# A change to a kernel

A Trainium2 kernel in Tile for eight cores. Each change is traced through the code before it is run; then its result is given, and at the end why.

## The inputs

From the reference program:

~~~python
D_MODEL = 1024
BATCH = 1
SEQ = 1024
DEPTH = 2
GRID_W = 64
CTX_LEN = 256
BLOCK = 128
RNN_WIDTH = D_MODEL
RNN_HEADS = RNN_WIDTH // 128
RNN_HEAD_DIM = RNN_WIDTH // RNN_HEADS
CONV_W = 4
CONV_LEFT = CONV_W // 2
LRU_C = 8.0
CMLP_WIDTH = D_MODEL // 2
CMLP_GROUPS = 4
CHUNK = 128
HEAD_DIM = 64
C_Q_HEADS = D_MODEL // (2 * HEAD_DIM)
C_KV_HEADS = C_Q_HEADS // 4
D_Q_HEADS = D_MODEL // (2 * HEAD_DIM)
D_KV_HEADS = D_Q_HEADS // 4
WINDOW = 128
ROPE_THETA = 10000.0
NEG_INF = -1e30
FFN_HIDDEN = -(-8 * D_MODEL // (3 * 256)) * 256
EVEN_SPLITS = (RNN_WIDTH, RNN_WIDTH, CMLP_WIDTH, CMLP_WIDTH)
EVEN_IN = sum(EVEN_SPLITS)
EVEN_MIX = RNN_WIDTH + CMLP_WIDTH
Q_SPLITS = (C_Q_HEADS * HEAD_DIM, D_Q_HEADS * HEAD_DIM)
KV_SPLITS = (C_KV_HEADS * HEAD_DIM, C_KV_HEADS * HEAD_DIM, D_KV_HEADS * HEAD_DIM, D_KV_HEADS * HEAD_DIM)
Q_COLS = sum(Q_SPLITS)
ODD_SPLITS = Q_SPLITS + KV_SPLITS
ODD_IN = sum(ODD_SPLITS)
ODD_MIX = Q_COLS
~~~

The reference program's inputs, by name, type and shape, before any split over the cores:

~~~text
x: bfloat16 [1, 1024, 1024]
c: bfloat16 [1, 1024]
ctx: bfloat16 [1, 256, 1024]
c_ctx: bfloat16 [1024]
ada_w: bfloat16 [2, 1024, 6144]
ada_b: bfloat16 [2, 6144]
ln1_g: bfloat16 [2, 1024]
ln1_b: bfloat16 [2, 1024]
ln2_g: bfloat16 [2, 1024]
ln2_b: bfloat16 [2, 1024]
ffn_w_in: bfloat16 [2, 1024, 5632]
ffn_w_out: bfloat16 [2, 2816, 1024]
ev_w_in: bfloat16 [1, 1024, 3072]
ev_w_out: bfloat16 [1, 1536, 1024]
rg_conv_w: bfloat16 [1, 4, 1024]
rg_conv_b: bfloat16 [1, 1024]
rg_gate_w: bfloat16 [1, 2, 2, 8, 128, 128]
rg_gate_b: bfloat16 [1, 2, 2, 1024]
rg_lambda: bfloat16 [1, 2, 1024]
cm_w_s: bfloat16 [1, 4, 128, 128]
cm_b_s: bfloat16 [1, 4, 128]
od_w_in: bfloat16 [1, 1024, 1536]
od_w_out: bfloat16 [1, 1024, 1024]
qn_g: bfloat16 [1, 64]
kn_g: bfloat16 [1, 64]
sink: bfloat16 [1, 8]
~~~

## The kernel

This version passes the check below. Parts that the changes do not touch are left out, as marked.

~~~python
import numpy as np
import ml_dtypes
import concourse.bass as bass
import concourse.tile as tile
from concourse import mybir
F32 = mybir.dt.float32
BF = mybir.dt.bfloat16
ACT = mybir.ActivationFunctionType
ALU = mybir.AluOpType
AX = mybir.AxisListType
GROUPS = [list(range(8))]
ALL = ("core_a", "core_b", "hbm")
ALPHA = float((2.0 * 2) ** 0.25)
EPS = 1e-6
NEG = -1e30
NF = 22
def input_shard_spec():
    return {
        "rg_conv_w": (None, None, ALL),
        "rg_conv_b": (None, ALL),
        "rg_gate_w": (None, None, None, ALL, None, None),
        "rg_gate_b": (None, None, None, ALL),
        "rg_lambda": (None, None, ALL),
    }
def _rope_tables():
    nf = 16
    row = np.repeat(np.arange(16, dtype=np.float32), 64)
    col = np.tile(np.arange(64, dtype=np.float32), 16)
    inv = (10000.0 ** (-np.arange(nf, dtype=np.float32) / nf)).astype(np.float32)
    ang = np.stack([row[:, None] * inv, col[:, None] * inv], axis=1).astype(np.float32)
    c, s = np.cos(ang), np.sin(ang)
    ct = np.stack([c, c], axis=2).reshape(1024, 64)
    st = np.stack([-s, s], axis=2).reshape(1024, 64)
    return np.concatenate([ct, st], axis=1).astype(np.float32)
def kernel(tc, ins, outs):
    nc = tc.nc
    PE, DVE, AC, PO, SP = nc.tensor, nc.vector, nc.scalar, nc.gpsimd, nc.sync
    pid = nc.partition_id()
    out = outs[0]
    rope_d = nc.inline_tensor(_rope_tables(), name="rope_tab")
    ident_d = nc.inline_tensor(np.eye(128).astype(ml_dtypes.bfloat16), name="ident_tab")
    identf_d = nc.inline_tensor(np.eye(16).astype(np.float32), name="identf_tab")
    q_i = np.arange(128)[:, None]
    k_i = np.arange(128)[None, :]
    mk = np.zeros((8, 128, 3, 128), np.float32)
    for c in range(8):
        mk[c, :, 0, :] = np.where(k_i >= q_i, 0.0, NEG) if c > 0 else NEG
        mk[c, :, 2, :] = np.where(k_i <= q_i, 0.0, NEG) if c < 7 else NEG
    mask_d = nc.inline_tensor(mk.astype(ml_dtypes.bfloat16), name="mask_tab")
    smat = np.where((np.arange(128)[:, None] % 32) == (np.arange(128)[None, :] % 32), 0.25, 0.0)
    smat_d = nc.inline_tensor(smat.astype(np.float32), name="smat_tab")
    x, ctx = ins["x"], ins["ctx"]
    ada_w, ada_b = ins["ada_w"], ins["ada_b"]
    evw, odw = ins["ev_w_in"], ins["od_w_in"]
    import contextlib
    stack = contextlib.ExitStack()
    with stack:
        P = stack.enter_context(tc.sbuf_pool(name="persist", bufs=1))
        W = stack.enter_context(tc.sbuf_pool(name="wts", bufs=8))
        LN = stack.enter_context(tc.sbuf_pool(name="lnr", bufs=4))
        XP = stack.enter_context(tc.sbuf_pool(name="xp", bufs=2))
        Z1 = stack.enter_context(tc.sbuf_pool(name="z1", bufs=1))
        Z = stack.enter_context(tc.sbuf_pool(name="zpool", bufs=1))
        psA = stack.enter_context(tc.psum_pool(name="psA", bufs=4))
        psY = stack.enter_context(tc.psum_pool(name="psY", bufs=2))
        psT = stack.enter_context(tc.psum_pool(name="psT", bufs=2))
        def pa(name="pa"):
            return psA.tile([128, 512], F32, name=name, tag="pa")
        def pt(dt=BF, name="pt"):
            return psT.tile([128, 1024 if dt == BF else 512], dt, name=name, tag="pt")
        def w8(shape, name):
            return W.tile(shape, BF, name=name, tag="w8")
        crow = P.tile([16, 128], BF, name="crow")
        SP.dma_start(out=crow[0:8, :], in_=ins["c"][0, :].rearrange("(k p) -> k p", p=128))
        SP.dma_start(out=crow[8:16, :], in_=ins["c_ctx"][:].rearrange("(k p) -> k p", p=128))
        ident = P.tile([128, 128], BF, name="ident")
        AC.dma_start(out=ident[:], in_=ident_d[:, :])
        identf = P.tile([16, 16], F32, name="identf")
        AC.dma_start(out=identf[:], in_=identf_d[:, :])
        ada1 = w8([128, 8, 256], "ada1")
        SP.dma_start(out=ada1[:], in_=ada_w[0, :, bass.ds(pid * 256, 256)].rearrange("(k p) c -> p k c", p=128))
        M0P = tc.sbuf_pool(name="mix0", bufs=1)
        M0 = M0P.__enter__()
        adab16 = M0.tile([2, 1536], BF, name="adab16")
        AC.dma_start(out=adab16[:, 0:256], in_=ada_b[0:1, bass.ds(pid * 256, 256)].to_broadcast([2, 256]))
        xt_c = w8([128, 2, 1024], "xt_c")
        SP.dma_start(out=xt_c[:], in_=ctx[0].rearrange("(t p) d -> p t d", p=128))
        xt_l = []
        for i in range(2):
            t = w8([128, 4, 1024], "xt_l")
            SP.dma_start(out=t[:], in_=x[0, i * 512:(i + 1) * 512, :].rearrange("(t p) d -> p t d", p=128))
            xt_l.append(t)
        wxg = w8([128, 8, 256], "wxg")
        SP.dma_start(out=wxg[:, :, 128:256], in_=evw[0, :, bass.ds(pid * 128 + 1024, 128)].rearrange("(k p) c -> p k c", p=128))
        SP.dma_start(out=wxg[:, :, 0:128], in_=evw[0, :, bass.ds(pid * 128, 128)].rearrange("(k p) c -> p k c", p=128))
        prow = P.tile([11, 128], BF, name="prow")
        AC.dma_start(out=prow[0:4, :], in_=ins["rg_conv_w"][0])
        AC.dma_start(out=prow[4:5, :], in_=ins["rg_conv_b"][:, :])
        AC.dma_start(out=prow[5:9, :], in_=ins["rg_gate_b"][0].rearrange("a b c -> (a b) c"))
        AC.dma_start(out=prow[9:11, :], in_=ins["rg_lambda"][0])
        gw = P.tile([128, 4, 128], BF, name="gw")
        AC.dma_start(out=gw[:], in_=ins["rg_gate_w"][0, :, :, 0].rearrange("a b i j -> i (a b) j"))
        lnrow = P.tile([48, 128], BF, name="lnrow")
        for n, (nm, l) in enumerate((("ln1_g", 0), ("ln1_b", 0), ("ln2_g", 0), ("ln2_b", 0), ("ln1_g", 1), ("ln1_b", 1))):
            PO.dma_start(out=lnrow[n * 8:(n + 1) * 8, :], in_=ins[nm][l].rearrange("(k p) -> k p", p=128))
        wuv = []
        for i in range(2):
            t = w8([128, 8, 512], "wuv")
            SP.dma_start(out=t[:], in_=evw[0, :, 2048 + 512 * i:2560 + 512 * i].rearrange("(k p) c -> p k c", p=128))
            wuv.append(t)
        wu, wv = wuv
        wug = w8([128, 8, 128], "wug")
        grp = pid % 4
        chk = pid // 4
        SP.dma_start(out=wug[:], in_=evw[0, :, bass.ds(grp * 128 + 2048, 128)].rearrange("(k p) c -> p k c", p=128))
        wsr = P.tile([128, 5, 128], BF, name="wsr")
        SP.dma_start(out=wsr[:, 0:4, :], in_=ins["cm_w_s"][0].rearrange("g p q -> p g q"))
        SP.dma_start(out=wsr[:, 4:5, :], in_=ins["cm_w_s"][0, bass.ds(grp, 1)].rearrange("g p q -> p g q"))
        bsr = P.tile([1, 5, 128], BF, name="bsr")
        SP.dma_start(out=bsr[0:1, 0:4, :], in_=ins["cm_b_s"][0:1])
        SP.dma_start(out=bsr[0:1, 4:5, :], in_=ins["cm_b_s"][0:1, bass.ds(grp, 1)])
        ada2 = w8([128, 8, 512], "ada2")
        SP.dma_start(out=ada2[:], in_=ada_w[0, :, bass.ds(pid * 512 + 2048, 512)].rearrange("(k p) c -> p k c", p=128))
        ada3 = []
        for i in range(2):
            t = w8([128, 8, 384], "ada3")
            SP.dma_start(out=t[:], in_=ada_w[1, :, bass.ds(pid * 768 + 384 * i, 384)].rearrange("(k p) c -> p k c", p=128))
            ada3.append(t)
        PO.dma_start(out=adab16[:, 256:768], in_=ada_b[0:1, bass.ds(pid * 512 + 2048, 512)].to_broadcast([2, 512]))
        PO.dma_start(out=adab16[:, 768:1536], in_=ada_b[1:2, bass.ds(pid * 768, 768)].to_broadcast([2, 768]))
        xo = P.tile([128, 1024], BF, name="xo")
        SP.dma_start(out=xo[:], in_=x[0, bass.ds(pid * 128, 128), :])
        co = P.tile([128, 2, 128], BF, name="co")
        for q in range(4):
            AC.dma_start(out=co[32 * q:32 * q + 32], in_=ctx[0, bass.ds(pid * 32, 32), :].rearrange("t (h q c) -> q t h c", h=2, q=4)[q])
        evo = []
        for i in range(3):
            t = w8([128, 4, 1024], "evo")
            SP.dma_start(out=t[:], in_=ins["ev_w_out"][0, i * 512:(i + 1) * 512, :].rearrange("(k p) c -> p k c", p=128))
            evo.append(t)
        smat_t = P.tile([128, 128], F32, name="smat_t")
        PO.dma_start(out=smat_t[:], in_=smat_d[:, :])
        epst = P.tile([128, 1], F32, name="epst")
        DVE.memset(epst[:], EPS)
        ones_r = P.tile([1, 128], BF, name="ones_r")
        DVE.memset(ones_r[:], 1.0)
        scrow = P.tile([16, 128], BF, name="scrow")
        AC.activation(scrow[:], crow[:], ACT.Silu)
        tps = pt()
        PE.transpose(tps[:, 0:16], scrow[:], ident[0:16, 0:16])
        sT = P.tile([128, 2, 8], BF, name="sT")
        DVE.tensor_copy(sT[:].rearrange("p a b -> p (a b)"), tps[:, 0:16])
# ... lines 153 to 155 left out
        arow1 = P.tile([2, 256], F32, name="arow1")
        DVE.tensor_tensor(arow1[:], aps[0:2, 0:256], adab16[:, 0:256], ALU.add)
        ag1 = P.tile([16, 256], F32, name="ag1")
        with tc.collective(replica_groups=GROUPS, shared_outs=[ag1[:]], sems=1) as cc:
            inc = cc.remote_dma_broadcast_einops(ag1[:], arow1[:], remote_sem=cc.sems[0], repeat="R p c -> S (R p) c")
            cc.wait_inc(cc.sems[0], inc, acquire=[ag1[:]])
        MBP = tc.sbuf_pool(name="mixb", bufs=11)
        MB = MBP.__enter__()
        xT = M0.tile([128, 8, 1280], BF, name="xT")
# ... lines 165 to 177 left out
        prm = P.tile([128, 11], F32, name="prm")
# ... lines 179 to 181 left out
        lnT = P.tile([128, 6, 8], F32, name="lnT")
        DVE.tensor_copy(lnT[:].rearrange("p a b -> p (a b)"), tps[:, 0:48])
        lam = prm[:, 9:11]
        sp1 = P.tile([128, 2], F32, name="sp1")
        AC.activation(sp1[:], lam, ACT.Abs)
        sp2 = P.tile([128, 2], F32, name="sp2")
        AC.activation(sp2[:], sp1[:], ACT.Exp, scale=-1.0)
        sp3 = P.tile([128, 2], F32, name="sp3")
        AC.activation(sp3[:], sp2[:], ACT.Ln, bias=1.0)
        sp4 = P.tile([128, 2], F32, name="sp4")
        DVE.tensor_scalar(sp4[:], lam, -1.0, 0.0, ALU.mult, ALU.max)
        kp = P.tile([128, 2], F32, name="kp")
        DVE.tensor_tensor(kp[:], sp3[:], sp4[:], ALU.add)
        DVE.tensor_scalar(kp[:], kp[:], 8.0, None, ALU.mult)
        kn = P.tile([128, 2], F32, name="kn")
        DVE.tensor_scalar(kn[:], kp[:], -1.0, None, ALU.mult)
        dg = P.tile([128, 4, 128], BF, name="dg")
        for j in range(4):
            DVE.tensor_scalar(dg[:, j, :], ident[:], prm[:, j:j + 1], None, ALU.mult)
        wsT = P.tile([128, 5, 128], BF, name="wsT")
# ... lines 202 to 208 left out
        m1 = P.tile([128, 2, 16], F32, name="m1")
        DVE.tensor_copy(m1[:].rearrange("p v (r j) -> p v r j", j=2), mps[:, 0:32].rearrange("p (j r v) -> p v r j", j=2, v=2))
        m1s = P.tile([128, 2, 8], F32, name="m1s")
# ... lines 212 to 215 left out
        aoT = M0.tile([128, 8, 128], BF, name="aoT")
        DVE.tensor_copy(aoT[:], xT[:, :, bass.ds(pid * 128 + 256, 128)])
        acT = M0.tile([128, 8, 128], BF, name="acT")
        DVE.tensor_copy(acT[:], xT[:, :, bass.ds(chk * 128, 128)])
        SEG = ((0, 256), (256, 512), (768, 512))
        xrp = MB.tile([128, 1286], BF, name="xrp", tag="b")
        for c0, c1 in ((0, 2), (258, 261), (1285, 1286)):
            DVE.memset(xrp[:, c0:c1], 0.0)
        PADO = (2, 261, 773)
# ... lines 225 to 230 left out
        xc = MB.tile([128, 1280], BF, name="xc", tag="b")
# ... lines 232 to 239 left out
        for d in range(2):
            rg = MB.tile([128, 1280], BF, name=f"rg{d}", tag="b")
            ig = MB.tile([128, 1280], BF, name=f"ig{d}", tag="b")
# ... lines 243 to 247 left out
            th = MB.tile([128, 1280], BF, name=f"th{d}", tag="b")
# ... lines 249 to 251 left out
        gg = MB.tile([128, 1280], BF, name="gg", tag="b")
# ... lines 253 to 271 left out
        uT = M0.tile([128, 512], BF, name="uT")
        AC.activation(uT[:], ups[:], ACT.Gelu_apprx_tanh)
        vg = M0.tile([128, 512], F32, name="vg")
        AC.activation(vg[:], vps[:], ACT.Gelu_apprx_tanh)
        vcg = M0.tile([128, 512], F32, name="vcg")
        AC.activation(vcg[:], vcps[:], ACT.Gelu_apprx_tanh)
        ucT = M0.tile([128, 128], BF, name="ucT")
        AC.activation(ucT[:], ucps[:, 0:128], ACT.Gelu_apprx_tanh)
        for d in range(2):
            rg, ig, th = sgs[d]
            aa = M0.tile([128, 1280], F32, name=f"aa{d}")
            AC.activation(aa[:], rg[:], ACT.Exp, scale=kn[:, d:d + 1])
            a2 = MB.tile([128, 1280], BF, name=f"a2{d}", tag="b")
# ... lines 285 to 287 left out
        def stats(dst, src_list, nm):
            st = M0.tile([128, len(src_list), 6], F32, name=nm + "s")
            for i, s_ in enumerate(src_list):
                DVE.bn_stats(st[:, i, :], s_)
            DVE.bn_aggr(dst, st[:].rearrange("p a b -> p (a b)"))
        mvv = M0.tile([128, 2, 2], F32, name="mvv")
        stats(mvv[:, 0, :], [vg[:]], "bv")
        stats(mvv[:, 1, :], [vcg[:]], "bvc")
        rsv = M0.tile([128, 2], F32, name="rsv")
        AC.activation(rsv[:], mvv[:, :, 1], ACT.Sqrt, bias=epst[:])
        DVE.reciprocal(rsv[:], rsv[:])
        for d in range(2):
# ... lines 300 to 302 left out
            h = MB.tile([128, 1280], BF, name=f"h{d}", tag="b")
# ... lines 304 to 309 left out
        vn = M0.tile([128, 512], BF, name="vn")
        DVE.tensor_scalar(vn[:], vg[:], mvv[:, 0, 0:1], rsv[:, 0:1], ALU.subtract, ALU.mult)
        vcn = M0.tile([128, 128], BF, name="vcn")
# ... lines 313 to 317 left out
        gmT = M0.tile([128, 4, 128], BF, name="gmT")
# ... lines 319 to 322 left out
        a2i = M0.tile([128, 8, 192], BF, name="a2i")
# ... lines 324 to 326 left out
        rec = MB.tile([128, 1280], BF, name="rec", tag="b")
# ... lines 328 to 330 left out
        a2o = M0.tile([128, 8, 192], BF, name="a2o")
        with tc.collective(replica_groups=GROUPS, shared_outs=[a2o[:]], sems=1) as cc:
            inc = cc.remote_dma_broadcast_einops(a2o[:], a2i[:], remote_sem=cc.sems[0], rearrange="R p S f -> S p R f")
            cc.wait_inc(cc.sems[0], inc, acquire=[a2o[:]])
        arow2 = M0.tile([2, 1280], BF, name="arow2")
        for off, n, wt in ((0, 512, ada2), (512, 384, ada3[0]), (896, 384, ada3[1])):
# ... lines 337 to 340 left out
        ag2b = M0.tile([16, 1280], BF, name="ag2b")
        with tc.collective(replica_groups=GROUPS, shared_outs=[ag2b[:]], sems=1, stream="s2") as cc:
            inc = cc.remote_dma_broadcast_einops(ag2b[:], arow2[:], remote_sem=cc.sems[0], repeat="R p c -> S (R p) c")
            cc.wait_inc(cc.sems[0], inc, acquire=[ag2b[:]])
        mps = pt(BF)
        for j in range(10):
            PE.transpose(mps[:, j * 16:(j + 1) * 16], ag2b[:, j * 128:(j + 1) * 128], ident[0:16, 0:16])
        m2 = P.tile([128, 2, 32], F32, name="m2")
        DVE.tensor_copy(m2[:].rearrange("p v (r j) -> p v r j", j=4), mps[:, 0:64].rearrange("p (j r v) -> p v r j", j=4, v=2))
        m3 = P.tile([128, 2, 48], F32, name="m3")
        DVE.tensor_copy(m3[:].rearrange("p v (r j) -> p v r j", j=6), mps[:, 64:160].rearrange("p (j r v) -> p v r j", j=6, v=2))
        AB = {}
        def make_ab(key, sh, sc, g, b):
            A = P.tile([128, 8], F32, name=f"A{key}")
            DVE.scalar_tensor_tensor(A[:], sc, 1.0, g, ALU.add, ALU.mult)
            B = P.tile([128, 8], F32, name=f"B{key}")
            DVE.scalar_tensor_tensor(B[:], sc, 1.0, b, ALU.add, ALU.mult)
            DVE.tensor_tensor(B[:], B[:], sh, ALU.add)
            AB[key] = (A, B)
# ... lines 360 to 363 left out
        def bcast_cols(name, l, m, ctxv):
# ... lines 365 to 376 left out
            if not ctxv:
                t = P.tile([128, 1024], BF, name=name)
# ... lines 379 to 386 left out
            t = P.tile([128, 2, 128], BF, name=name)
# ... lines 388 to 402 left out
        def ln_rows(nm, l):
            t = LN.tile([128, 1024], BF, name=f"{nm}_{l}", tag="lnr")
            AC.dma_start(out=t[:], in_=ins[nm][l:l + 1, :].to_broadcast([128, 1024]))
            return t
        def ln_rows_c(nm, l):
            t = P.tile([128, 2, 128], BF, name=f"{nm}c_{l}")
            for q in range(4):
                AC.dma_start(out=t[32 * q:32 * q + 32], in_=ins[nm][l].rearrange("(h q c) -> q h c", h=2, q=4)[q:q + 1].to_broadcast([32, 2, 128]))
            return t
        def z_half(z, st, hf, yps, g, hres, first):
            sl = slice(hf * 512, (hf + 1) * 512)
            t = Z.tile([128, 512], F32, name="zt", tag="zt")
            DVE.tensor_tensor(t[:], yps[:], g[:, sl], ALU.mult)
            if first:
                DVE.scalar_tensor_tensor(z[:, sl], hres[:, sl], ALPHA, t[:], ALU.mult, ALU.add)
            else:
                DVE.tensor_tensor(z[:, sl], hres[:, sl], t[:], ALU.add)
            DVE.bn_stats(st[:, hf, :], z[:, sl])
        def ln_finish(z, st, zn):
            mv = Z.tile([128, 2], F32, name="mv", tag="mv")
            DVE.bn_aggr(mv[:], st[:].rearrange("p a b -> p (a b)"))
            rs = Z.tile([128, 1], F32, name="rs", tag="rs")
            AC.activation(rs[:], mv[:, 1:2], ACT.Sqrt, bias=epst[:])
            DVE.reciprocal(rs[:], rs[:])
            for hf in range(2):
                sl = slice(hf * 512, (hf + 1) * 512)
                DVE.tensor_scalar(zn[:, sl], z[:, sl], mv[:, 0:1], rs[:], ALU.subtract, ALU.mult)
        def lat_transposed(zn, key, dstT):
            A, B = AB[key]
            ps = pt()
            for k in range(8):
                PE.transpose(ps[:, k * 128:(k + 1) * 128], zn[:, k * 128:(k + 1) * 128], ident[:])
            for k in range(8):
                if k % 2 == 0:
                    DVE.tensor_scalar(dstT[:, k, 0:128], ps[:, k * 128:(k + 1) * 128], A[:, k:k + 1], B[:, k:k + 1], ALU.mult, ALU.add)
                else:
                    AC.activation(dstT[:, k, 0:128], ps[:, k * 128:(k + 1) * 128], ACT.Identity, bias=B[:, k:k + 1], scale=A[:, k:k + 1])
        def residual(zn, gname, bname, l, hres):
            g = ln_rows(gname, l)
            b = ln_rows(bname, l)
            PO.tensor_tensor(hres[:], zn[:], g[:], ALU.mult)
            PO.tensor_tensor(hres[:], hres[:], b[:], ALU.add)
            PO.tensor_scalar(hres[:], hres[:], ALPHA, 0.0, ALU.mult, ALU.add)
        def ctx_ln(yps, g, hres, first, key, dstT, off):
            z = Z.tile([128, 256], F32, name="zc", tag="zc")
# ... lines 448 to 453 left out
            st = Z.tile([128, 6], F32, name="cst", tag="cst")
            DVE.bn_stats(st[:], z[:])
            mv = Z.tile([128, 2], F32, name="cmv", tag="cmv")
# ... lines 457 to 460 left out
            ms = Z.tile([128, 2], F32, name="cms", tag="cms")
            DVE.tensor_copy(ms[:], sp[:, 0:2])
            vr = Z.tile([128, 1], F32, name="cvr", tag="cvr")
# ... lines 464 to 467 left out
            zn = Z.tile([128, 256], BF, name="znc", tag="znc")
            DVE.tensor_scalar(zn[:], z[:], ms[:, 0:1], vr[:], ALU.subtract, ALU.mult)
            A, B = AB[key]
# ... lines 471 to 473 left out
            tmp = Z.tile([128, 8, 32], F32, name="ctmp", tag="ctmp")
# ... lines 475 to 477 left out
        gcs = M0.tile([128, 4, 32], BF, name="gcs")
        DVE.tensor_copy(gcs[:], a2o[:, bass.ds(chk * 4, 4), 160:192])
        def evo_k(k):
            return evo[k // 4][:, k % 4, :]
        x2T = XP.tile([128, 8, 160], BF, name="x2T", tag="x")
        yc = psY.tile([128, 512], F32, name="yc", tag="y")
# ... lines 484 to 490 left out
        zl = Z1.tile([128, 1024], F32, name="zl", tag="z")
        stl = P.tile([128, 2, 6], F32, name="stl")
        for hf in range(2):
            y = psY.tile([128, 512], F32, name="yl", tag="y")
# ... lines 495 to 501 left out
        zn1 = Z1.tile([128, 1024], BF, name="zn1", tag="zn")
        ln_finish(zl, stl, zn1)
        lat_transposed(zn1, "f0l", x2T)
        hres = P.tile([128, 1024], F32, name="hres")
        residual(zn1, "ln1_g", "ln1_b", 0, hres)
        hc = P.tile([128, 2, 128], F32, name="hc")
# ... lines 508 to 514 left out
        HP = stack.enter_context(tc.sbuf_pool(name="hid", bufs=1))
        SGP = stack.enter_context(tc.sbuf_pool(name="sgp", bufs=3))
        fin, fout = ins["ffn_w_in"], ins["ffn_w_out"]
        def load_ffn(l):
            wi, wo = [], []
            for i in range(11):
# ... lines 521 to 531 left out
        def ffn_in(wi, xx, n, hid):
            for i in range(11):
                gp, up = pa("gp"), pa("up")
                for ps, u in ((gp, 0), (up, 1)):
                    for fi in range(2):
                        for k in range(8):
                            c0 = u * 256 + fi * 128
                            PE.matmul(ps[:, fi * n:(fi + 1) * n], wi[i][:, k, c0:c0 + 128], xx[:, k, 0:n], start=(k == 0), stop=(k == 7))
                sg = SGP.tile([128, 320], BF, name="sg", tag="sg")
                AC.activation(sg[:, 0:2 * n], gp[:, 0:2 * n], ACT.Silu)
                DVE.tensor_tensor(hid[:, 2 * i:2 * i + 2, :].rearrange("p a b -> p (a b)"), sg[:, 0:2 * n], up[:, 0:2 * n], ALU.mult)
        def wo_f(wo, hf, f):
            return wo[hf * 3 + f // 8][:, f % 8, :]
        wi0, wo0 = load_ffn(0)
# ... lines 546 to 556 left out
        hid0 = HP.tile([128, NF, 160], BF, name="hid0", tag="hid")
        ffn_in(wi0, x2T, 160, hid0)
        x3T = XP.tile([128, 8, 160], BF, name="x3T", tag="x")
        zl2 = Z1.tile([128, 1024], F32, name="zl2", tag="z")
        stl2 = P.tile([128, 2, 6], F32, name="stl2")
        def lat_half(wo, hid, hf):
            y = psY.tile([128, 512], F32, name="yl", tag="y")
            for f in range(NF):
                PE.matmul(y[:], hid[:, f, 0:128], wo_f(wo, hf, f), start=(f == 0), stop=(f == NF - 1))
            return y
# ... lines 567 to 569 left out
        for f in range(NF):
            for hf in range(2):
                for q in range(4):
                    PE.matmul(yc[32 * q:32 * q + 32, hf * 128:(hf + 1) * 128], hid0[:, f, 128:160], wo_f(wo0, hf, f)[:, q * 128:(q + 1) * 128],
                              start=(f == 0 and hf == 0), stop=(f == NF - 1), tile_position=(0, 32 * q), skip_group_check=True)
        ctx_ln(yc, g2c0, hc, False, "m1c", x3T, 128)
        AT = stack.enter_context(tc.sbuf_pool(name="attn", bufs=1))
        KT = AT.tile([65, 4, 1280], BF, name="KT")
        kg = AT.tile([128, 64], BF, name="kg")
        AC.dma_start(out=kg[:], in_=ins["kn_g"][0:1, :].to_broadcast([128, 64]))
        qg = AT.tile([128, 64], BF, name="qg")
        AC.dma_start(out=qg[:], in_=ins["qn_g"][0:1, :].to_broadcast([128, 64]))
        rope = AT.tile([128, 2, 64], F32, name="rope")
        AC.dma_start(out=rope[:], in_=rope_d[bass.ds(pid * 128, 128), :].rearrange("p (a b) -> p a b", a=2))
        mask = AT.tile([128, 3, 128], BF, name="mask")
        AC.dma_start(out=mask[:], in_=mask_d[bass.ds(pid, 1)].rearrange("a p t k -> (a p) t k"))
        snk = AT.tile([128, 8], BF, name="snk")
        AC.dma_start(out=snk[:], in_=ins["sink"][0:1, :].to_broadcast([128, 8]))
        snkf = AT.tile([128, 8], F32, name="snkf")
        PO.tensor_copy(snkf[:], snk[:])
        def swap16(ap):
            return ap.rearrange("p (a b c) -> p a b c", a=2, b=2)[:, :, ::-1, :]
        tabs = {}
        for nm, g in (("q", qg), ("k", kg)):
            ca = AT.tile([128, 64], F32, name="ca" + nm)
            PO.tensor_tensor(ca[:], rope[:, 0, :], g[:], ALU.mult)
            sa = AT.tile([128, 64], F32, name="sa" + nm)
            gs = AT.tile([128, 64], F32, name="gs" + nm)
# ... lines 598 to 600 left out
        tabs["n"] = (rope[:, 0, :], rope[:, 1, :])
        kvc = pa("kvc")
        for k in range(8):
            for q in range(4):
                PE.matmul(kvc[32 * q:32 * q + 32, 0:128], x3T[:, k, 128:160], wkv[:, k, q * 128:(q + 1) * 128],
                          start=(k == 0), stop=(k == 7), tile_position=(0, 32 * q))
        kvcs = AT.tile([128, 128], BF, name="kvcs")
        DVE.tensor_copy(kvcs[32:128, :], kvc[32:128, 0:128]) if False else None
        AC.copy(kvcs[:], kvc[:, 0:128])
        sqc = AT.tile([32, 128], F32, name="sqc")
        AC.activation(sqc[:], kvc[0:32, 0:128], ACT.Square)
        ssc = AT.tile([32, 2], F32, name="ssc")
        DVE.tensor_reduce(ssc[:], sqc[:].rearrange("p (h d) -> p h d", h=2), AX.X, ALU.add)
        AC.activation(ssc[:], ssc[:], ACT.Sqrt, bias=epst[0:32, :], scale=1.0 / 64)
        DVE.reciprocal(ssc[:], ssc[:])
        for h in range(2):
            DVE.scalar_tensor_tensor(kvcs[0:32, h * 64:(h + 1) * 64], kvc[0:32, h * 64:(h + 1) * 64], ssc[:, h:h + 1], kg[0:32, :], ALU.mult, ALU.mult)
        kcs = AT.tile([64, 4, 32], BF, name="kcs")
        for b, p0 in enumerate((0, 64)):
            kcp = pt()
            for j in range(2):
                PE.transpose(kcp[0:64, j * 32:(j + 1) * 32], kvcs[p0:p0 + 32, j * 64:(j + 1) * 64], ident[p0:p0 + 32, p0:p0 + 32])
            DVE.tensor_copy(kcs[:, 2 * b:2 * b + 2, :].rearrange("p a b -> p (a b)"), kcp[0:64, 0:64])
        vcd = nc.dram_tensor("vcd", [32, 256], BF)
        PO.dma_start(out=vcd[:, 0:128], in_=kvcs[32:64, :])
        PO.dma_start(out=vcd[:, 128:256], in_=kvcs[96:128, :])
        vcg_d = nc.dram_tensor("vcg_d", [256, 256], BF)
        kcr = AT.tile([64, 8, 4, 32], BF, name="kcr")
        with tc.collective(replica_groups=GROUPS, shared_outs=[kcr[:], vcg_d[:, :]], sems=2) as cc:
            inc = cc.remote_dma_broadcast_einops(kcr[:], kcs[:], remote_sem=cc.sems[0], repeat="R p a c -> S p R a c")
            cc.wait_inc(cc.sems[0], inc, acquire=[kcr[:]])
            inc = cc.remote_dma_broadcast_einops(vcg_d[:, :], vcd[:, :], remote_sem=cc.sems[1], repeat="R t c -> S (R t) c")
            cc.wait_inc(cc.sems[1], inc, acquire=[vcg_d[:, :]])
        y = lat_half(wo0, hid0, 1)
        z_half(zl2, stl2, 1, y, g2l0, hres, False)
        zn2 = Z1.tile([128, 1024], BF, name="zn2", tag="zn")
        ln_finish(zl2, stl2, zn2)
        lat_transposed(zn2, "m1l", x3T)
        residual(zn2, "ln2_g", "ln2_b", 0, hres)
        PO.memset(KT[64:65], 1.0)
        for j in range(4):
            PO.tensor_copy(KT[0:64, j, 0:256].rearrange("p (r c) -> p r c", r=8), kcr[:, :, j, :])
        VC = AT.tile([128, 2, 4, 65], BF, name="VC")
        PO.memset(VC[:, :, :, 64:65], 1.0)
        for t in range(2):
            AC.dma_start(out=VC[:, t, :, 0:64], in_=vcg_d[t * 128:(t + 1) * 128, :].rearrange("p (j d) -> p j d", j=4))
        def proj(wt, nm):
            ps = pa(nm)
            for k in range(8):
                PE.matmul(ps[:], x3T[:, k, 0:128], wt[:, k, :], start=(k == 0), stop=(k == 7))
            return ps
        def rms(ps, c0, nh, nm):
            sq = AT.tile([128, nh * 64], F32, name="sq" + nm)
            AC.activation(sq[:], ps[:, c0:c0 + nh * 64], ACT.Square)
            ss = AT.tile([128, nh], F32, name="ss" + nm)
            DVE.tensor_reduce(ss[:], sq[:].rearrange("p (h d) -> p h d", h=nh), AX.X, ALU.add)
            AC.activation(ss[:], ss[:], ACT.Sqrt, bias=epst[:], scale=1.0 / 64)
            DVE.reciprocal(ss[:], ss[:])
            return ss
        def rope_apply(dst, ps, c0, nh, tab, rs, nm):
            ca, sa = tabs[tab]
            xn = AT.tile([128, nh, 64], F32, name="xn" + nm)
            src = ps[:, c0:c0 + nh * 64].rearrange("p (h d) -> p h d", h=nh)
            if rs is not None:
                DVE.tensor_tensor(xn[:], src, rs[:].unsqueeze(2).to_broadcast([128, nh, 64]), ALU.mult)
            else:
                AC.copy(xn[:], src)
            t1 = AT.tile([128, nh, 64], F32, name="t1" + nm)
            DVE.tensor_tensor(t1[:], xn[:], ca.unsqueeze(1).to_broadcast([128, nh, 64]), ALU.mult)
            t2 = AT.tile([128, nh, 64], F32, name="t2" + nm)
            v4 = lambda ap: ap.rearrange("p h (a b c) -> p (h a) b c", a=2, b=2)
            for b in range(2):
                xs = xn[:].rearrange("p h (a b c) -> p h a b c", a=2, b=2)[:, :, :, 1 - b, :]
                so = t2[:].rearrange("p h (a b c) -> p h a b c", a=2, b=2)[:, :, :, b, :]
                sv = sa.rearrange("p (a b c) -> p a b c", a=2, b=2)[:, :, b, :].unsqueeze(1).to_broadcast([128, nh, 2, 16])
                PO.tensor_tensor(so, xs, sv, ALU.mult)
            DVE.tensor_tensor(dst, t1[:], t2[:], ALU.add)
        kvp = proj(wkv, "kvp")
        krs = rms(kvp, 0, 2, "k")
        kn_ = AT.tile([128, 4, 64], BF, name="kn_")
        rope_apply(kn_[:, 0:2, :], kvp, 0, 2, "k", krs, "ck")
        rope_apply(kn_[:, 2:4, :], kvp, 256, 2, "n", None, "dk")
        vl = AT.tile([128, 4, 65], BF, name="vl")
        DVE.memset(vl[:, :, 64:65], 1.0)
        for b in range(2):
            AC.copy(vl[:, 2 * b:2 * b + 2, 0:64], kvp[:, 128 + 256 * b:256 + 256 * b].rearrange("p (h d) -> p h d", h=2))
        kps = pt()
        for j in range(4):
            PE.transpose(kps[0:64, j * 128:(j + 1) * 128], kn_[:, j, :], ident[:])
        kls = AT.tile([64, 4, 128], BF, name="kls")
        DVE.tensor_copy(kls[:].rearrange("p a b -> p (a b)"), kps[0:64, 0:512])
        klr = AT.tile([64, 8, 4, 128], BF, name="klr")
        VL = AT.tile([128, 8, 4, 65], BF, name="VL")
        with tc.collective(replica_groups=GROUPS, shared_outs=[klr[:], VL[:]], sems=2) as cc:
            inc = cc.remote_dma_broadcast_einops(klr[:], kls[:], remote_sem=cc.sems[0], repeat="R p a c -> S p R a c")
            cc.wait_inc(cc.sems[0], inc, acquire=[klr[:]])
            inc = cc.remote_dma_broadcast_einops(VL[:], vl[:], remote_sem=cc.sems[1], repeat="R p a c -> S p R a c")
            cc.wait_inc(cc.sems[1], inc, acquire=[VL[:]])
        QT = AT.tile([65, 2, 8, 128], BF, name="QT")
        for b, (wt, tab, nm) in enumerate(((wcq, "q", "cq"), (wdq, "n", "dq"))):
            qp = proj(wt, "qp" + nm)
            rs = rms(qp, 0, 8, nm) if b == 0 else None
            qn = AT.tile([128, 8, 64], BF, name="qn" + nm)
            rope_apply(qn[:], qp, 0, 8, tab, rs, nm)
            qps = pt()
            for h in range(8):
                PE.transpose(qps[0:64, h * 128:(h + 1) * 128], qn[:, h, :], ident[:])
            AC.mul(QT[0:64, b].rearrange("p a b -> p (a b)"), qps[0:64, :], 0.125)
        KW = AT.tile([65, 2, 3, 128], BF, name="KW")
        VW = AT.tile([128, 3, 2, 65], BF, name="VW")
        PO.memset(KW[64:65], 1.0)
        slots = ((pid * 7) // 8, pid, 7 - ((7 - pid) * 7) // 8)
        for t, sl in enumerate(slots):
            DVE.tensor_copy(KW[0:64, :, t, :], klr[:, bass.ds(sl, 1), 2:4, :].rearrange("p o j c -> p (o j) c"))
            DVE.tensor_copy(VW[:, t, :, :], VL[:, bass.ds(sl, 1), 2:4, :].rearrange("p o j c -> p (o j) c"))
        for j in range(2):
            DVE.tensor_copy(KT[0:64, j, 256:1280].rearrange("p (r c) -> p r c", r=8), klr[:, :, j, :])
        mx = AT.tile([128, 2, 8, 3], F32, name="mx")
        nm_ = AT.tile([128, 2, 8], BF, name="nm_")
        for h in range(8):
            kv = h // 4
            ps = pa("smw")
            PE.matmul(ps[:, 0:384], QT[0:64, 1, h, :], KW[0:64, kv, :, :], start=True, stop=False)
            PE.matmul(ps[:, 0:384], ident[:], mask[:], start=False, stop=True)
            DVE.reduce_max(mx[:, 1, h, 0:1], ps[:, 0:384], AX.X)
            ps = pa("smc")
            PE.matmul(ps[:, 0:256], QT[0:64, 1, h, :], KT[0:64, 2 + kv, 0:256], start=True, stop=True)
            DVE.reduce_max(mx[:, 1, h, 1:2], ps[:, 0:256], AX.X)
        DVE.tensor_copy(mx[:, 1, :, 2], snkf[:])
        for h in range(8):
            kv = h // 4
            for t, (o, n) in enumerate(SEG):
                ps = pa("smg")
                PE.matmul(ps[:, 0:n], QT[0:64, 0, h, :], KT[0:64, kv, o:o + n], start=True, stop=True)
                DVE.reduce_max(mx[:, 0, h, t:t + 1], ps[:, 0:n], AX.X)
        O = AT.tile([128, 2, 8, 64], BF, name="O")
        esk = AT.tile([128, 8], F32, name="esk")
        PT = stack.enter_context(tc.sbuf_pool(name="ptp", bufs=6))
        for b in (1, 0):
            DVE.reduce_max(nm_[:, b, :], mx[:, b], AX.X, negate=True)
            if b == 1:
                DVE.tensor_tensor(esk[:], snkf[:], nm_[:, 1, :], ALU.add)
                AC.activation(esk[:], esk[:], ACT.Exp)
            for kv in range(2):
                rp = pa("rp")
                for h in range(4):
                    PE.matmul(rp[64:65, h * 128:(h + 1) * 128], nm_[:, b, 4 * kv + h:4 * kv + h + 1], ident[:], start=True, stop=True, tile_position=(0, 64))
                AC.copy(QT[64:65, b, 4 * kv:4 * kv + 4, :].rearrange("p a b -> p (a b)"), rp[64:65, :])
            for kv in range(2):
                oacc = psY.tile([128, 512], F32, name="oacc", tag="y")
                qrhs = QT[:, b, 4 * kv:4 * kv + 4, :].rearrange("p a b -> p (a b)")
                tiles = [(KT[:, 2 * b + kv, t * 128:(t + 1) * 128], VC[:, t, 2 * b + kv, :], None) for t in range(2)]
                if b == 0:
                    tiles += [(KT[:, kv, 256 + r * 128:256 + (r + 1) * 128], VL[:, r, kv, :], None) for r in range(8)]
                else:
                    tiles += [(KW[:, kv, t, :], VW[:, t, kv, :], {0: 0, 2: 2}.get(t)) for t in range(3)]
                for i, (kt, vt, mi) in enumerate(tiles):
                    sp = pa("sT")
                    PE.matmul(sp[:], kt, qrhs, start=True, stop=(mi is None))
                    if mi is not None:
                        PE.matmul(sp[:].rearrange("p (h q) -> p h q", h=4), mask[:, mi, :], ident[:].unsqueeze(1).to_broadcast([128, 4, 128]), start=False, stop=True)
                    pT = PT.tile([128, 512], BF, name="pT", tag="pT")
                    AC.activation(pT[:], sp[:], ACT.Exp)
                    for h in range(4):
                        PE.matmul(oacc[:, h * 65:(h + 1) * 65], pT[:, h * 128:(h + 1) * 128], vt, start=(i == 0 and h == 0), stop=(i == len(tiles) - 1), skip_group_check=True)
                ov = oacc[:, 0:260].rearrange("p (h d) -> p h d", h=4)
                den = AT.tile([128, 4], F32, name=f"den{b}{kv}")
                if b == 1:
                    DVE.tensor_tensor(den[:], ov[:, :, 64], esk[:, 4 * kv:4 * kv + 4], ALU.add)
                    DVE.reciprocal(den[:], den[:])
                else:
                    DVE.reciprocal(den[:], ov[:, :, 64])
                DVE.tensor_tensor(O[:, b, 4 * kv:4 * kv + 4, :], ov[:, :, 0:64], den[:].unsqueeze(2).to_broadcast([128, 4, 64]), ALU.mult)
        OT = AT.tile([128, 8, 128], BF, name="OT")
        ops = pt()
        of = O[:].rearrange("p b h d -> p (b h d)")
        for k in range(8):
            PE.transpose(ops[:, k * 128:(k + 1) * 128], of[:, k * 128:(k + 1) * 128], ident[:])
        DVE.tensor_copy(OT[:, 0:4, :].rearrange("p a b -> p (a b)"), ops[:, 0:512])
        AC.copy(OT[:, 4:8, :].rearrange("p a b -> p (a b)"), ops[:, 512:1024])
        wi1, wo1 = load_ffn(1)
        x4T = XP.tile([128, 8, 128], BF, name="x4T", tag="x")
        zl3 = Z1.tile([128, 1024], F32, name="zl3", tag="z")
        stl3 = P.tile([128, 2, 6], F32, name="stl3")
        for hf in range(2):
            y = psY.tile([128, 512], F32, name="yl", tag="y")
            for k in range(8):
                PE.matmul(y[:], OT[:, k, :], odo[k // 4][:, k % 4, hf * 512:(hf + 1) * 512], start=(k == 0), stop=(k == 7))
            z_half(zl3, stl3, hf, y, g1l1, hres, False)
        zn3 = Z1.tile([128, 1024], BF, name="zn3", tag="zn")
        ln_finish(zl3, stl3, zn3)
        lat_transposed(zn3, "f1l", x4T)
        residual(zn3, "ln1_g", "ln1_b", 1, hres)
        lg, lb = ln_rows("ln2_g", 1), ln_rows("ln2_b", 1)
        hid1 = HP.tile([128, NF, 128], BF, name="hid1", tag="hid")
        ffn_in(wi1, x4T, 128, hid1)
        zl4 = Z1.tile([128, 1024], F32, name="zl4", tag="z")
        stl4 = P.tile([128, 2, 6], F32, name="stl4")
        for hf in range(2):
            y = lat_half(wo1, hid1, hf)
            z_half(zl4, stl4, hf, y, g2l1, hres, False)
        zf = zl4
        ln_finish(zl4, stl4, zf)
        ob = Z1.tile([128, 1024], BF, name="ob", tag="zn")
        for hf in range(2):
            sl = slice(hf * 512, (hf + 1) * 512)
            DVE.tensor_tensor(zf[:, sl], zf[:, sl], lg[:, sl], ALU.mult)
            DVE.tensor_tensor(ob[:, sl], zf[:, sl], lb[:, sl], ALU.add)
        obd = nc.dram_tensor("obd", [1024, 1024], BF)
        with tc.collective(replica_groups=GROUPS, shared_outs=[obd[:, :]], sems=1) as cc:
            inc = cc.remote_dma_broadcast_einops(obd[:, :], ob[:], remote_sem=cc.sems[0], repeat="R p c -> S (R p) c")
            cc.wait_inc(cc.sems[0], inc, acquire=[obd[:, :]])
        SP.dma_start(out=out[0], in_=obd[:, :])
~~~

## The check

Each version is built for the chip and then run in the instruction-level simulator with its race detector on. The run must end, and the outputs must be finite and agree with the reference within bounds. A version can fail by a data race, a semaphore race, a deadlock, NaN or inf, wrong values, a read of memory that it has not written, or a refusal by the build. The simulator fills memory that was never written with NaN and refuses most reads of bytes that still belong to an earlier tile. Tile gives a tile its slot at its first write; tiles of one tag take their slots in the order in which the code first writes them, while other ready work may be reordered; a deadlock over slots is found when the kernel is built.

## Change 1, to the kernel above

~~~diff
--- before.py
+++ after.py
@@ -3,6 +3,7 @@
 import concourse.bass as bass
 import concourse.tile as tile
 from concourse import mybir
+from concourse.libnrt import PhysicalAddress, get_dma_mask_from_physical, logical_to_physical_core_id
 F32 = mybir.dt.float32
 BF = mybir.dt.bfloat16
 ACT = mybir.ActivationFunctionType
@@ -717,52 +718,63 @@
             DVE.tensor_copy(KT[0:64, j, 256:1280].rearrange("p (r c) -> p r c", r=8), klr[:, :, j, :])
         mx = AT.tile([128, 2, 8, 3], F32, name="mx")
         nm_ = AT.tile([128, 2, 8], BF, name="nm_")
-        for h in range(8):
-            kv = h // 4
-            ps = pa("smw")
-            PE.matmul(ps[:, 0:384], QT[0:64, 1, h, :], KW[0:64, kv, :, :], start=True, stop=False)
-            PE.matmul(ps[:, 0:384], ident[:], mask[:], start=False, stop=True)
-            DVE.reduce_max(mx[:, 1, h, 0:1], ps[:, 0:384], AX.X)
-            ps = pa("smc")
-            PE.matmul(ps[:, 0:256], QT[0:64, 1, h, :], KT[0:64, 2 + kv, 0:256], start=True, stop=True)
-            DVE.reduce_max(mx[:, 1, h, 1:2], ps[:, 0:256], AX.X)
         DVE.tensor_copy(mx[:, 1, :, 2], snkf[:])
-        for h in range(8):
-            kv = h // 4
-            for t, (o, n) in enumerate(SEG):
-                ps = pa("smg")
-                PE.matmul(ps[:, 0:n], QT[0:64, 0, h, :], KT[0:64, kv, o:o + n], start=True, stop=True)
-                DVE.reduce_max(mx[:, 0, h, t:t + 1], ps[:, 0:n], AX.X)
         O = AT.tile([128, 2, 8, 64], BF, name="O")
         esk = AT.tile([128, 8], F32, name="esk")
         PT = stack.enter_context(tc.sbuf_pool(name="ptp", bufs=6))
-        for b in (1, 0):
-            DVE.reduce_max(nm_[:, b, :], mx[:, b], AX.X, negate=True)
-            if b == 1:
-                DVE.tensor_tensor(esk[:], snkf[:], nm_[:, 1, :], ALU.add)
-                AC.activation(esk[:], esk[:], ACT.Exp)
-            for kv in range(2):
-                rp = pa("rp")
+        def max_steps(b, kv):
+            steps = []
+            for h in range(4 * kv, 4 * kv + 4):
+                if b == 1:
+                    def win(h=h):
+                        ps = pa("smw")
+                        PE.matmul(ps[:, 0:384], QT[0:64, 1, h, :], KW[0:64, kv, :, :], start=True, stop=False)
+                        PE.matmul(ps[:, 0:384], ident[:], mask[:], start=False, stop=True)
+                        DVE.reduce_max(mx[:, 1, h, 0:1], ps[:, 0:384], AX.X)
+                    def cx(h=h):
+                        ps = pa("smc")
+                        PE.matmul(ps[:, 0:256], QT[0:64, 1, h, :], KT[0:64, 2 + kv, 0:256], start=True, stop=True)
+                        DVE.reduce_max(mx[:, 1, h, 1:2], ps[:, 0:256], AX.X)
+                    steps += [win, cx]
+                else:
+                    for t, (o, n) in enumerate(SEG):
+                        def gl(h=h, t=t, o=o, n=n):
+                            ps = pa("smg")
+                            PE.matmul(ps[:, 0:n], QT[0:64, 0, h, :], KT[0:64, kv, o:o + n], start=True, stop=True)
+                            DVE.reduce_max(mx[:, 0, h, t:t + 1], ps[:, 0:n], AX.X)
+                        steps.append(gl)
+            def fin():
+                hsl = slice(4 * kv, 4 * kv + 4)
+                DVE.reduce_max(nm_[:, b, hsl], mx[:, b, hsl], AX.X, negate=True)
+                if b == 1:
+                    DVE.tensor_tensor(esk[:, hsl], snkf[:, hsl], nm_[:, 1, hsl], ALU.add)
+                    AC.activation(esk[:, hsl], esk[:, hsl], ACT.Exp)
+                rp = pt(F32, "rp")
                 for h in range(4):
                     PE.matmul(rp[64:65, h * 128:(h + 1) * 128], nm_[:, b, 4 * kv + h:4 * kv + h + 1], ident[:], start=True, stop=True, tile_position=(0, 64))
-                AC.copy(QT[64:65, b, 4 * kv:4 * kv + 4, :].rearrange("p a b -> p (a b)"), rp[64:65, :])
-            for kv in range(2):
-                oacc = psY.tile([128, 512], F32, name="oacc", tag="y")
-                qrhs = QT[:, b, 4 * kv:4 * kv + 4, :].rearrange("p a b -> p (a b)")
-                tiles = [(KT[:, 2 * b + kv, t * 128:(t + 1) * 128], VC[:, t, 2 * b + kv, :], None) for t in range(2)]
-                if b == 0:
-                    tiles += [(KT[:, kv, 256 + r * 128:256 + (r + 1) * 128], VL[:, r, kv, :], None) for r in range(8)]
-                else:
-                    tiles += [(KW[:, kv, t, :], VW[:, t, kv, :], {0: 0, 2: 2}.get(t)) for t in range(3)]
-                for i, (kt, vt, mi) in enumerate(tiles):
-                    sp = pa("sT")
-                    PE.matmul(sp[:], kt, qrhs, start=True, stop=(mi is None))
-                    if mi is not None:
-                        PE.matmul(sp[:].rearrange("p (h q) -> p h q", h=4), mask[:, mi, :], ident[:].unsqueeze(1).to_broadcast([128, 4, 128]), start=False, stop=True)
-                    pT = PT.tile([128, 512], BF, name="pT", tag="pT")
-                    AC.activation(pT[:], sp[:], ACT.Exp)
-                    for h in range(4):
-                        PE.matmul(oacc[:, h * 65:(h + 1) * 65], pT[:, h * 128:(h + 1) * 128], vt, start=(i == 0 and h == 0), stop=(i == len(tiles) - 1), skip_group_check=True)
+                DVE.tensor_copy(QT[64:65, b, hsl, :].rearrange("p a b -> p (a b)"), rp[64:65, :])
+            return steps, fin
+        def soft_steps(b, kv):
+            oacc = psY.tile([128, 512], F32, name="oacc", tag="y")
+            qrhs = QT[:, b, 4 * kv:4 * kv + 4, :].rearrange("p a b -> p (a b)")
+            tiles = [(KT[:, 2 * b + kv, t * 128:(t + 1) * 128], VC[:, t, 2 * b + kv, :], None) for t in range(2)]
+            if b == 0:
+                tiles += [(KT[:, kv, 256 + r * 128:256 + (r + 1) * 128], VL[:, r, kv, :], None) for r in range(8)]
+            else:
+                tiles += [(KW[:, kv, t, :], VW[:, t, kv, :], {0: 0, 2: 2}.get(t)) for t in range(3)]
+            pTs = {}
+            def score(i):
+                kt, vt, mi = tiles[i]
+                sp = pt(F32, "sT")
+                PE.matmul(sp[:], kt, qrhs, start=True, stop=(mi is None))
+                if mi is not None:
+                    PE.matmul(sp[:].rearrange("p (h q) -> p h q", h=4), mask[:, mi, :], ident[:].unsqueeze(1).to_broadcast([128, 4, 128]), start=False, stop=True)
+                pTs[i] = PT.tile([128, 512], BF, name="pT", tag="pT")
+                AC.activation(pTs[i][:], sp[:], ACT.Exp)
+            def av(i):
+                for h in range(4):
+                    PE.matmul(oacc[:, h * 65:(h + 1) * 65], pTs[i][:, h * 128:(h + 1) * 128], tiles[i][1], start=(i == 0 and h == 0), stop=(i == len(tiles) - 1), skip_group_check=True)
+            def fin():
                 ov = oacc[:, 0:260].rearrange("p (h d) -> p h d", h=4)
                 den = AT.tile([128, 4], F32, name=f"den{b}{kv}")
                 if b == 1:
@@ -771,6 +783,32 @@
                 else:
                     DVE.reciprocal(den[:], ov[:, :, 64])
                 DVE.tensor_tensor(O[:, b, 4 * kv:4 * kv + 4, :], ov[:, :, 0:64], den[:].unsqueeze(2).to_broadcast([128, 4, 64]), ALU.mult)
+            n = len(tiles)
+            steps = [lambda: score(0)]
+            for i in range(1, n):
+                steps.append(lambda i=i: (score(i), av(i - 1)))
+            steps.append(lambda: (av(n - 1), fin()))
+            return steps
+        order = [(0, 0), (0, 1), (1, 0), (1, 1)]
+        msteps, mfin = max_steps(*order[0])
+        for st in msteps:
+            st()
+        mfin()
+        for gi, g in enumerate(order):
+            ss = soft_steps(*g)
+            ms, mf = max_steps(*order[gi + 1]) if gi + 1 < 4 else ([], None)
+            total = len(ss)
+            done = 0
+            for i, st in enumerate(ss):
+                while done < len(ms) and done * total <= i * len(ms):
+                    ms[done]()
+                    done += 1
+                st()
+            while done < len(ms):
+                ms[done]()
+                done += 1
+            if mf:
+                mf()
         OT = AT.tile([128, 8, 128], BF, name="OT")
         ops = pt()
         of = O[:].rearrange("p b h d -> p (b h d)")
@@ -799,15 +837,30 @@
         for hf in range(2):
             y = lat_half(wo1, hid1, hf)
             z_half(zl4, stl4, hf, y, g2l1, hres, False)
-        zf = zl4
-        ln_finish(zl4, stl4, zf)
-        ob = Z1.tile([128, 1024], BF, name="ob", tag="zn")
+        evs = [w8([128, 8, 512], "ev") for _ in range(2)]
+        mv4 = Z.tile([128, 2], F32, name="mv4", tag="mv")
+        DVE.bn_aggr(mv4[:], stl4[:].rearrange("p a b -> p (a b)"))
+        rs4 = Z.tile([128, 1], F32, name="rs4", tag="rs")
+        AC.activation(rs4[:], mv4[:, 1:2], ACT.Sqrt, bias=epst[:])
+        DVE.reciprocal(rs4[:], rs4[:])
+        obs = []
         for hf in range(2):
             sl = slice(hf * 512, (hf + 1) * 512)
-            DVE.tensor_tensor(zf[:, sl], zf[:, sl], lg[:, sl], ALU.mult)
-            DVE.tensor_tensor(ob[:, sl], zf[:, sl], lb[:, sl], ALU.add)
-        obd = nc.dram_tensor("obd", [1024, 1024], BF)
-        with tc.collective(replica_groups=GROUPS, shared_outs=[obd[:, :]], sems=1) as cc:
-            inc = cc.remote_dma_broadcast_einops(obd[:, :], ob[:], remote_sem=cc.sems[0], repeat="R p c -> S (R p) c")
-            cc.wait_inc(cc.sems[0], inc, acquire=[obd[:, :]])
-        SP.dma_start(out=out[0], in_=obd[:, :])
+            ob = Z1.tile([128, 512], BF, name=f"ob{hf}")
+            zf = Z.tile([128, 512], F32, name="zf", tag="zt")
+            DVE.scalar_tensor_tensor(zf[:], zl4[:, sl], mv4[:, 0:1], lg[:, sl], ALU.subtract, ALU.mult)
+            DVE.scalar_tensor_tensor(ob[:], zf[:], rs4[:], lb[:, sl], ALU.mult, ALU.add)
+            obs.append(ob)
+        with tc.collective(replica_groups=GROUPS, shared_outs=[e[:] for e in evs], sems=2) as cc:
+            for arm in tc.SwitchCoreId([mybir.EngineType.Pool]):
+                me = arm.logical % 8
+                dst = PhysicalAddress.from_phys(logical_to_physical_core_id(arm.logical - me, arm.node_id_4, trn_type="TRN2"), node_id=arm.node_id_4)
+                mask = get_dma_mask_from_physical(int(arm) % 128, logical_to_physical_core_id(arm.logical - me, arm.node_id_4, trn_type="TRN2"))
+                for hf in range(2):
+                    cc.remote_dma(evs[hf][:, me, :], obs[hf][:], remote_sem=cc.sems[hf], pid=dst.pnc, routing_id=dst.rid, dma_engine_mask=mask)
+                if me == 0:
+                    peers = [get_dma_mask_from_physical(logical_to_physical_core_id(arm.logical + r, arm.node_id_4, trn_type="TRN2"), int(arm) % 128) for r in range(8)]
+                    for hf in range(2):
+                        cc.wait_inc(cc.sems[hf], sum(bin(m).count("1") for m in peers), acquire=[evs[hf][:]])
+        for hf in range(2):
+            SP.dma_start(out=out[0, :, hf * 512:(hf + 1) * 512].rearrange("(r p) c -> p r c", p=128), in_=evs[hf][:])
~~~

### Trace

1. The diff, hunk by hunk.
   - The import adds `PhysicalAddress`, `get_dma_mask_from_physical` and `logical_to_physical_core_id`.
   - The attention hunk splits the row maxima into `max_steps(b, kv)`. It uses psA for `smw/smc/smg`, and psT tag "pt" for `rp`. It touches `mx`, `nm_`, `esk` and row 64 of `QT`.
   - `soft_steps(b, kv)` moves the scores from psA to psT "pt". `oacc` stays in psY tag "y" and `pT` in the 6-slot pool.
   - The driver runs groups (0,0), (0,1), (1,0), (1,1), interleaving the next group's maxima.
   - The tail hunk takes two `evs` of tag "w8", `mv4` and `rs4` in tags "mv" and "rs", `zf` in tag "zt", and new tags `ob0` and `ob1` in Z1. It sends to one core with raw `cc.remote_dma` on two semaphores, waits only where `me == 0`, and stores `out` from `evs`.

2. Loop variables in closures. `win`, `cx` and `gl` bind h, t, o and n by default argument; kv and b are parameters of the enclosing call. `lambda i=i: (score(i), av(i - 1))` binds i, and `n` in `soft_steps` is assigned once. The later `mask = get_dma_mask_from_physical(...)` rebinds the name that `score` and `win` read. All their calls have returned by then, so the attention mask tile is what they saw. Closed.

3. Maxima before use.
   - First trip: `max_steps(0,0)` has 4 heads x 3 segments = 12 steps, writing `mx[:, 0, 0:4, 0:3]`. `mfin` reduces [128,4,3] to `nm_[:, 0, 0:4]`.
   - Middle trip: during group (0,1), `max_steps(1,0)` has 8 steps filling columns 0 and 1. Column 2 comes from `DVE.tensor_copy(mx[:, 1, :, 2], snkf[:])`, traced before all of them.
   - Last trip: (1,1) gets `ms = []`, and its maxima ran during (1,0).
   - Each group's soft steps are traced after its `mf()`, so `QT[64:65, b, hsl]` is written before `qrhs` reads it. Tile's tracking supplies the semaphores.

4. Does the interleave drop a maximum step? For (0,0), total is 11 (one first step, nine middle, one last) and `len(ms)` is 12. At i=0 only done=0 qualifies; at i=10 the condition is done*11 <= 120, giving done through 10; the trailing `while` runs step 11. For (1,x), total is 6 and the trailing loop again finishes. Nothing is lost.

5. PSUM slots. `pt(F32)` is [128,512] F32, 2 KiB, one bank, the same as BF 1024. Pools are 4+2+2 = 8 banks as before. Could two "pt" slots deadlock? `score(i)` writes sp; its Exp reads it and frees it. The write of score(i+2) needs only Exp(i), which needs a `pT` slot out of six; pT(i) is freed by av(i), traced after score(i+1). At most two are pending. `rp` is freed by its DVE copy. No cycle.

6. `oacc` accumulation. Only i=0, h=0 has start. The Trainium skill's PSUM page says that first matmul clears the bank's bits for the quadrants, so the first matmuls of h=1..3 overwrite their disjoint columns and later i add. No other group shares that bank. `ov` is read after the last av. Closed.

7. `DVE.tensor_copy(QT[64:65, ...], rp[64:65, :])` reads fp32 PSUM at partition 64 and writes bf16 SBUF at partition 64. The matmul wrote exactly that row. DVE may read PSUM, and the narrow write is in SBUF. Legal.

8. Tail arithmetic. `zf = (z - mean) * lg`, then `ob = zf * rs4 + lb`, equals the old order. `rs4` is [128,1] F32, a legal scalar. `ob0` and `ob1` add 2 x 1 KiB; the total cannot be formed because `load_ffn` is partly left out.

9. Addresses and counts on the receiver. `me = arm.logical % 8`, and the destination is `arm.logical - me`, the group's core 0. Each sender writes `evs[hf][:, me, :]`, [128,512], so on core 0 the eight blocks r=0..7 fill [128,8,512] completely. The wait adds the popcounts of eight masks built with the same (sender, leader) arguments as the senders'. One semaphore per half prevents mixing the halves. On core 0, `acquire=[evs[hf][:]]` orders the SP store after arrival. The output view `(r p) c -> p r c` matches block r. Core 0 closes.

10. Slot handover on core 0. `evs` take w8 slots used by earlier weights, 128x8x512 bf16 = 8 KiB per partition, fitting the tag. `shared_outs` names both for the collective. Whether the raw sends wait for the leader's readiness is inside the builder and not settled by printed lines; the Trainium skill does not say.

11. What do cores 1 to 7 have in `evs`? The old broadcast used `"R p c -> S (R p) c"`, so every core's `obd` received all rows, and each core waited. Now every send carries `pid=dst.pnc` of the leader. On core 3, for instance, no line writes `evs[0]` or `evs[1]`: its own send goes to core 0, and no peer targets core 3. The wait is inside `if me == 0`, so core 3 has none.

12. Is the store also limited to core 0? The last lines, `for hf in range(2): SP.dma_start(out=out[0, :, hf * 512:...]..., in_=evs[hf][:])`, stand outside the `SwitchCoreId` loop and under no condition. Core 3 therefore reads 128 x 8 x 512 elements of each tile, none of them written under that name. The bytes are those of an earlier w8 tile in the slot, or NaN if the slot was never filled. The check refuses most reads of bytes that still belong to an earlier tile. Even without that refusal, the `out` of cores 1 to 7 would hold stale weights.

13. Weighing. Attention closes in steps 2 to 7, and core 0's gather closes apart from readiness, which is only possible as a fault. The unconditional store on seven cores is certain on every schedule. The forecast is a refused read of `evs` on a core other than the leader. It would be a pass only if reads there are treated as acquired and just the leader's output is compared.

Verdict before the run: it reads memory that it has not written, or goes out of bounds (chance of passing: 35 in 100).

### Result

The version read memory that it had not written, or went out of bounds.

~~~text
concourse.bass_interp.WorkerFailure: Worker process crashed during simulation: 2 (exit code 1), 4 (exit code 1), 5 (exit code 1), 6 (exit code 1), 7 (exit code 1), 8 (exit code 1)
Worker 2 raised RuntimeError: Attempt to read data for sbuf tensor ev_2984 (id: 304) accessed memory that's potentially conflicting with
- wi1_2437 (line 73, id: 268)
(The other workers' errors are in this exception's `raised`, and on stderr.)
~~~

## Trying a fix

Steps 11 and 12 found this fault. Worker 2's line names `ev_2984` (id 304), never filled off the leader, and the slot's earlier tile `wi1_2437` (id 268). The store needs the leader's condition; a `SwitchCoreId` on Pool after the collective supplies it, past the acquired counts.

~~~diff
--- before.py
+++ after.py
@@ -863,4 +863,6 @@
                     for hf in range(2):
                         cc.wait_inc(cc.sems[hf], sum(bin(m).count("1") for m in peers), acquire=[evs[hf][:]])
-        for hf in range(2):
-            SP.dma_start(out=out[0, :, hf * 512:(hf + 1) * 512].rearrange("(r p) c -> p r c", p=128), in_=evs[hf][:])
+        for arm in tc.SwitchCoreId([mybir.EngineType.Pool]):
+            if arm.logical % 8 == 0:
+                for hf in range(2):
+                    PO.dma_start(out=out[0, :, hf * 512:(hf + 1) * 512].rearrange("(r p) c -> p r c", p=128), in_=evs[hf][:])
~~~

No other core then reads `evs`. On the leader the store comes after the join, so it waits for the full count of each half. The store moves to Pool because the switch names only that engine; it casts nothing. No tile is added. Two risks remain: the check may compare the output of cores 1 to 7, which now stays unwritten, or the raw sends may hide a second fault in the handover of the slots. Chance of passing: 66 in 100.

The patched version passed the check.

The pass confirms that confining the store to the leader closes the refused read, and that the check accepts outputs left unwritten on cores 1 to 7. It also settles the forecast's doubt over the raw sends in the simulator only, since the patched version was not run on a chip. The patch cures the fault and keeps the gather on one core; it gives up only the store's place on the SP queue.

## Why change 1 failed

The deciding rule, that a read of bytes still belonging to an earlier tile is refused, comes from the check and the message. A settled fact completes it: by default `cc.wait_inc` executes nothing and makes later uses of the acquired buffers wait for a count, so it cannot supply bytes to a core that receives none. Before the change the broadcast filled `obd` on all cores, which protected the unconditional store.

On a chip the code would make the other cores write stale weights into their own `out`. Whether those outputs matter is not settled by the printed code; the patched version leaves them unwritten.

The trace in hindsight. The forecast was right, and steps 11 and 12 decided it. Step 11's "core 3 has none" holds for its arm only: a use after the join waits for the leader's total, up to which the join pads the other arms, and that padding brings no bytes. Recounted, these hold: step 4's 11 soft steps of (0,0), with the 12 maximum steps of (0,1) run between them and the one with index 11 left to the trailing loop; step 5's 4+2+2 banks; and step 9's eight [128,512] blocks.

Step 10's "Whether the raw sends wait for the leader's readiness" remains a doubt for the failing run, which stopped at the read; the patched version keeps the same sends and passes in the simulator. Step 8 leaned on the partly omitted `load_ffn` and step 10 on the builder, as they said.

To carry over. When an all-core broadcast becomes a send to one core, check that every later read of the receive buffer is either confined to that core, in an arm that covers the reading engine, or made on a core that has written those bytes under the receive buffer's own name in some other way.
